# A change to a kernel

A Trainium2 kernel in Tile. Each change is traced through the code before it is run; then its result is given, and at the end why.

## The inputs

From the reference program:

~~~python
D_MODEL = 1024
BATCH = 1
SEQ = 2048
DEPTH = 1
GLA_HEADS = 4
GLA_DK = 64
GLA_DV = 128
GLA_GATE_RANK = 16
GLA_GATE_TAU = 16.0
GLA_CHUNK = 64
GLA_QK = GLA_HEADS * GLA_DK
GLA_V = GLA_HEADS * GLA_DV
ATTN_HEADS = 8
ATTN_HEAD_DIM = 64
ATTN_DIM = ATTN_HEADS * ATTN_HEAD_DIM
DILATED_PAIRS = ((128, 1), (512, 4), (2048, 16))
ATTN_BLOCK = 128
MIX_WIDTH = GLA_V + ATTN_DIM
IN_SPLITS = (GLA_QK, GLA_QK, GLA_V, GLA_V, GLA_GATE_RANK, ATTN_DIM, ATTN_DIM, ATTN_DIM)
IN_WIDTH = sum(IN_SPLITS)
D_FF = 2816
CONV_WIDTH = 3
N_MOD = 6
EPS = 1e-6
kernel_name = "hybrid_gla_dilated_attn_convffn_block"
_drawn_inputs = setup_inputs
def setup_inputs(seed: int = 0) -> dict:
    key = jax.random.key(seed)
    ks = jax.random.split(key, 17)
    f32 = jnp.float32
    L = DEPTH
    def nrm(k, shape, scale):
        return jax.random.normal(k, shape, f32) * scale
    return {
        "x": nrm(ks[0], (BATCH, SEQ, D_MODEL), 1.0),
        "c": nrm(ks[1], (BATCH, D_MODEL), 1.0),
        "w_ada": nrm(ks[2], (L, D_MODEL, N_MOD * D_MODEL), 0.5 * D_MODEL ** -0.5),
        "b_ada": nrm(ks[3], (L, N_MOD * D_MODEL), 0.02),
        "norm1_g": 1.0 + nrm(ks[4], (L, D_MODEL), 0.02),
        "w_in": nrm(ks[5], (L, D_MODEL, IN_WIDTH), D_MODEL ** -0.5),
        "gla_w_gate": nrm(ks[6], (L, GLA_GATE_RANK, GLA_QK), GLA_GATE_RANK ** -0.5),
        "gla_b_gate": nrm(ks[7], (L, GLA_QK), 0.02),
        "gla_norm_g": 1.0 + nrm(ks[8], (L, GLA_DV), 0.02),
        "q_norm_g": 1.0 + nrm(ks[9], (L, ATTN_HEAD_DIM), 0.02),
        "k_norm_g": 1.0 + nrm(ks[10], (L, ATTN_HEAD_DIM), 0.02),
        "w_out": nrm(ks[11], (L, MIX_WIDTH, D_MODEL), MIX_WIDTH ** -0.5),
        "norm2_g": 1.0 + nrm(ks[12], (L, D_MODEL), 0.02),
        "w_up": nrm(ks[13], (L, D_MODEL, 2 * D_FF), D_MODEL ** -0.5),
        "conv_w": nrm(ks[14], (L, CONV_WIDTH, 2 * D_FF), CONV_WIDTH ** -0.5),
        "conv_b": nrm(ks[15], (L, 2 * D_FF), 0.02),
        "w_down": nrm(ks[16], (L, D_FF, D_MODEL), D_FF ** -0.5),
    }
def setup_inputs(seed=0):
    import zlib
    import numpy as np
    out = dict(_drawn_inputs(seed))
    spreads = {}
    factors = {'norm1_g': 8.0,
     'gla_b_gate': 8.0,
     'gla_norm_g': 8.0,
     'q_norm_g': 8.0,
     'k_norm_g': 8.0,
     'norm2_g': 8.0,
     'conv_b': 8.0}
    for name, (base, spread) in spreads.items():
        noise = np.random.default_rng([zlib.crc32(name.encode()), seed]).standard_normal(out[name].shape)
        drawn = base * np.exp(spread * noise) if base else spread * noise
        out[name] = __import__('jax').numpy.asarray(drawn.astype(out[name].dtype))
    for name, factor in factors.items():
        out[name] = (out[name] * factor).astype(out[name].dtype)
    return out
~~~

## The kernel

This version passes the check below. Parts that the changes do not touch are left out, as marked.

~~~python
import math
from contextlib import ExitStack
import numpy as np
import concourse.bass as bass
import concourse.tile as tile
from concourse import mybir
from concourse.masks import make_identity
F32 = mybir.dt.float32
F32R = mybir.dt.float32r
U32 = mybir.dt.uint32
AF = mybir.ActivationFunctionType
ALU = mybir.AluOpType
AX = mybir.AxisListType
PSUM = bass.MemoryType.PSUM
DRAM = bass.MemoryType.DRAM
P = 128
T = 512
NCH = 4
KD = 8
NF = 22
EPS = 1e-6
BIG = 1e30
GATE = 6
FIRST = (0, 1, 2, 3)
LEAD = 1
ORDER0 = "g0 g1 g2 g3 V0 q0 q1 W0 q2 q3 V1 q4 q5 q6 q7 W1".split()
ORDER = "W0 V0 q0 q1 q2 g0 q3 V1 q4 g1 q5 q6 g2 q7 g3 W1".split()
CONST_COLS = {}
TC = dict(schedule_with_timeline_sim=True)
# ... lines 30 to 33 left out
    def win(t, d):
        far = np.where(half == 0, -P, 64)[:, None] + np.arange(64)[None, :]
        mid = np.broadcast_to(np.arange(-64, 64)[None, :], (P, P))
        rel = t[:, None] - np.concatenate([far, mid, far], 1)
        b = np.where((rel >= 0) & (rel <= P), -float(d) * rel, -BIG)
        return np.concatenate([b, np.where(half[:, None] == 0, -BIG, b[:, 0:64])], 1)
# ... lines 40 to 64 left out
def mask_table():
    p = np.arange(P) % 32
    q = np.arange(32)
    ms = []
    for s in (16, 8, 4, 2, 1):
        same = p[:, None] // (2 * s) == q[None, :] // (2 * s)
        ms.append(same & (p[:, None] % (2 * s) < s) & (q[None, :] % (2 * s) >= s))
    return np.ascontiguousarray(np.concatenate(ms, 1).astype(np.uint32))
def scale_table():
    h = 2 * np.arange(4)[None, :] + np.arange(P)[:, None] // 64
    return 0.125 * 2.0 ** (h + 1.0)
def sum_table():
    p = np.arange(P)
    blk = (p[:, None] // 64 == p[None, :] // 64) / 64.0
    tri = (p[:, None] <= p[None, :]) / 16.0
    return np.ascontiguousarray(np.concatenate([blk, tri], 1).astype(np.float32))
CONSTS = const_table()
SUMS = sum_table()
MASKS = mask_table()
TABS = (KD, KD, 48, 1, 1, 132, 44, 4)
def beside(a, na, b, nb):
    acc = 0.0
    done = object()
    for _ in b:
        acc += na / nb
        while acc >= 1.0:
            acc -= 1.0
            if next(a, done) is done:
                acc = -1e9
    for _ in a:
        pass
def along(a, na, b, nb):
    acc = 0.0
    done = object()
    for _ in b:
        acc += na / nb
        while acc >= 1.0:
            acc -= 1.0
            if next(a, done) is done:
                acc = -1e9
        yield
    for _ in a:
        pass
def chain(*gs):
    for g in gs:
        yield from g
class K:
    def __init__(self, tc, A, ctx):
        self.tc, self.nc, self.A, self.ctx = tc, tc.nc, A, ctx
        pool = lambda name, bufs, **kw: ctx.enter_context(tc.tile_pool(name=name, bufs=bufs, **kw))
# ... lines 115 to 123 left out
        self.at = pool("at", 1)
# ... lines 125 to 130 left out
    def cload(self, name, shape, dt=F32):
        t = self.const.tile(list(shape), dt, name=name + "_sb")
        self.loads.append(self.nc.sync.dma_start(t, self.A[name]))
        return t
    def C(self, name):
        o, n = CONST_COLS[name]
        return self.ct[:, o:o + n]
    def pa(self, name="psa"):
        return self.psa.tile([P, T], F32, name="psa")
    def pg(self):
        return self.psg.tile([P, T], F32, name="psg")
    @property
    def dq(self):
        return self.nc.gpsimd if self.planned else self.nc.sync
    def copy(self, out, in_):
        self.evac += 1
        if self.evac % 2:
            self.nc.scalar.copy(out, in_)
        else:
            self.nc.vector.tensor_copy(out, in_)
    def consts(self):
        nc, A = self.nc, self.A
        self.ct = self.const.tile(list(CONSTS.shape), F32, name="consts_sb")
# ... lines 154 to 156 left out
        self.halo = self.const.tile([P, 44, 2], F32, name="halo")
        raw = self.at.tile([P, T], F32, name="graw", tag="pt", bufs=5)
        self.gw = self.const.tile([96, 256], F32R, name="gw")
# ... lines 160 to 169 left out
        self.blk = self.const.tile([P, P], F32R, name="blk")
        self.tri = self.const.tile([P, P], F32R, name="tri")
        sums = self.at.tile([P, T], F32, name="sums", tag="pt", bufs=5)
# ... lines 173 to 175 left out
        self.st = self.const.tile([P, 4, P], F32, name="state")
        nc.vector.memset(self.st, 0.0)
        self.sb = []
        for i in range(2):
            t = self.const.tile([P, 4, P], F32, name=f"sbd{i}")
            nc.vector.memset(t, 0.0)
            self.sb.append(t)
    def scratch(self):
        d = lambda n, s: self.dr.tile(list(s), F32, name=n)
        self.D = []
        for c in range(NCH):
            self.D.append(dict(
                gq=d(f"gq{c}", [2, P, T]), gk=d(f"gk{c}", [2, P, T]), gv=d(f"gv{c}", [T, T]), rg=d(f"rg{c}", [T, T]),
                la=d(f"la{c}", [T, 256]),
                q=d(f"q{c}", [4, P, T]), qn=d(f"qn{c}", [4, P, T]), k=d(f"k{c}", [4, P, T]), kn=d(f"kn{c}", [4, P, T]), k4=d(f"k4{c}", [4, P, T]), v=d(f"v{c}", [4, T, P]),
                y=d(f"y{c}", [8, P, T]), x1=d(f"x1{c}", [8, P, T])))
    def wslot(self, src, n=1024):
        nc = self.nc
        raw = self.wraw.tile([P, 1088], F32, name="wraw")
        ld = self.dq.dma_start(raw[:, :n], src)
        if self.held:
            self.tie(ld, self.held.pop())
        hi = self.whi.tile([P, 1088], F32R, name="whi")
        lo = self.wlo.tile([P, 1088], F32R, name="wlo")
        nc.scalar.copy(hi[:, :n], raw[:, :n])
        nc.vector.tensor_tensor(lo[:, :n], raw[:, :n], hi[:, :n].bitcast(F32), op=ALU.subtract)
        return hi, lo
    def wblock(self, src, k, m):
        hi, lo = self.wslot(src, k * m)
        vh = hi[:, :k * m].rearrange("p (k m) -> p k m", k=k)
        vl = lo[:, :k * m].rearrange("p (k m) -> p k m", k=k)
        return [(vh[:, i], vl[:, i]) for i in range(k)]
# ... lines 208 to 221 left out
        def down(g):
            n = min(4, NF - 4 * g)
            yield from (("w_down", (4 * g + q,), n, 1024 // n) for q in range(n))
        def ffn(c):
            for g in range(6):
                for f in range(4 * g, min(4 * g + 4, NF)):
                    yield from (("w_up", (f + NF * half,), KD, P) for half in range(2))
                if g:
                    yield from down(g - 1)
            if c == NCH - 1:
                yield from down(5)
# ... lines 233 to 241 left out
    def weights(self, name, *idx, ahead=3):
        while len(self.wready) <= self.wpos + ahead and self.wleft:
            n, i, k, m = self.wleft.pop(0)
            self.wready.append(((n, i), self.wblock(self.A[n][i], k, m)))
        key, w = self.wready[self.wpos]
        assert key == (name, idx), (key, name, idx)
        self.wready[self.wpos] = None
        self.wpos += 1
        return w
    def mm3(self, ps, ws, hs, first=True, shared=False):
        nc = self.nc
        n = len(ws)
        for k in range(n):
            (wh, wl), (hh, hl) = ws[k], hs[k]
            nc.tensor.matmul(ps, wh, hh, start=first and k == 0, stop=False, skip_group_check=shared)
            nc.tensor.matmul(ps, wh, hl, start=False, stop=False, skip_group_check=shared)
            self.lastmm = nc.tensor.matmul(ps, wl, hh, start=False, stop=k == n - 1, skip_group_check=shared)
        self.hist.append((n, self.lastmm))
    def ada_setup(self):
        nc, c = self.nc, self.A["c"]
        self.cond = self.const.tile([P, 1024], F32, name="cond")
# ... lines 263 to 267 left out
        self.qgs = self.const.tile([P, 4], F32, name="qgs")
        self.kgs = self.const.tile([P, 1], F32, name="kgs")
        self.ones = self.const.tile([P, P], F32R, name="ones")
        nc.vector.memset(self.ones.bitcast(F32), 1.0 / 1024)
        self.eps = self.const.tile([P, 1], F32, name="eps")
        nc.vector.memset(self.eps, EPS)
        th = self.at.tile([P, 1024], F32, name="th", tag="v4", bufs=1)
        tanh = nc.scalar.activation(th, self.cond, AF.Tanh, scale=0.5)
        pre = nc.scalar.preload_act_table_set("natural_log_exp_and_others")
        self.tc.add_manual_dep(pre.ins, tanh.ins.name, mybir.DependencyInfo(mybir.DependencyClass.Sync, mybir.DependencyReason.DATA))
# ... lines 278 to 280 left out
        self.mod = self.const.tile([P, 48], F32, name="mod")
        self.G1 = self.const.tile([P, KD], F32, name="G1")
        self.G2 = self.const.tile([P, KD], F32, name="G2")
    def tie(self, inst, to):
        self.tc.add_manual_dep(inst.ins, to.ins.name, mybir.DependencyInfo(mybir.DependencyClass.Sync, mybir.DependencyReason.DATA))
    def after(self, inst):
        self.tc.add_manual_dep(inst.ins, self.gate_ins.ins.name, mybir.DependencyInfo(mybir.DependencyClass.Sync, mybir.DependencyReason.DATA))
    def soon(self, inst, n=20):
        for m, mm in reversed(self.hist):
            n -= m
            if n < 0:
                break
        self.tc.add_manual_dep(inst.ins, mm.ins.name, mybir.DependencyInfo(mybir.DependencyClass.Sync, mybir.DependencyReason.DATA))
    def ada_load(self, b, raws, q=None):
        n = 1024 // len(raws)
        for i, raw in enumerate(raws):
            (q or self.nc.sync).dma_start(raw, self.A["w_ada"][b][:, i * n:(i + 1) * n])
        return b, raws
    def ada(self, b, raws):
        n = 1024 // len(raws)
        m = self.mod[:, b:b + 1]
        for i, raw in enumerate(raws):
            self.last = self.nc.vector.tensor_tensor_reduce(raw, raw, self.cond[:, i * n:(i + 1) * n], 0.5, m if i else self.ba[:, b:b + 1], ALU.mult, ALU.add, m)
        self.ada_end(b)
    def ada_end(self, b):
        nc = self.nc
        m = self.mod[:, b:b + 1]
        for j, G, g in ((1, self.G1, self.n1), (4, self.G2, self.n2)):
            if b // KD == j:
                k = b % KD
                nc.vector.scalar_tensor_tensor(G[:, k:k + 1], m, 1.0, g[:, k:k + 1], op0=ALU.add, op1=ALU.mult)
    def ada_late(self):
# ... lines 313 to 316 left out
        for n in range(len(parts) + 2):
            if n < len(parts):
                b, j = parts[n]
                raw = self.gp.tile([P, T], F32, name="wada", tag=("ghi", "glo")[j])
# ... lines 321 to 324 left out
            if n >= 2:
# ... lines 326 to 328 left out
                self.tc.add_manual_dep(t.ins, self.lastmm.ins.name, mybir.DependencyInfo(mybir.DependencyClass.Sync, mybir.DependencyReason.DATA))
# ... lines 330 to 332 left out
    def load_x(self, c):
        xs = []
        for k in range(KD):
            t = self.xp.tile([P, T], F32, name="x")
            self.dq.dma_start(t, self.A["xT"][c, k])
            xs.append(t)
        return xs
    def newton(self, y, v, n):
        nc = self.nc
        t = self.gp.tile([P, T], F32, name="nwt", tag="ghi")[:, :n]
        nc.vector.scalar_tensor_tensor(t, v, self.eps[:, 0:1], y, op0=ALU.add, op1=ALU.mult)
        nc.vector.tensor_tensor(t, t, y, op=ALU.mult)
        nc.vector.scalar_tensor_tensor(y, t, -3.0, y, op0=ALU.add, op1=ALU.mult)
    def norm_stats(self, src, step=False):
        acc = None
        for k in range(KD):
            acc = self.square(acc, src(k))
        return self.norm_end(acc, step)
    def square(self, acc, x, sq=None):
        nc = self.nc
        if sq is None:
            sq = self.tmp.tile([P, T], F32, name="sq", bufs=3)
        nc.scalar.activation(sq, x, AF.Square)
        if acc is None:
            acc = self.tmp.tile([P, T], F32, name="rstd", bufs=2)
            nc.vector.tensor_copy(acc, sq)
        else:
            nc.vector.tensor_tensor(acc, acc, sq, op=ALU.add)
        return acc
    def norm_end(self, acc, step=False, split=False, more=()):
        nc = self.nc
        ms = self.pa()
        if split:
            hi, lo = (self.tmp.tile([P, T], F32R, name="sq", bufs=3) for _ in range(2))
# ... lines 367 to 373 left out
        rstd = self.tmp.tile([P, T], F32, name="rstd", bufs=2)
        nc.scalar.activation(rstd, ms, AF.Ln, bias=self.eps)
        nc.scalar.activation(rstd, rstd, AF.Exp, scale=-0.5)
        if step:
            t = self.tmp.tile([P, T], F32, name="sq", bufs=3)
# ... lines 379 to 382 left out
        return rstd
    def norm_mod(self, src, rstd, G, sh, keep=False):
        return [self.norm_mod1(src(k), k, rstd, G, sh, keep) for k in range(KD)]
    def norm_mod1(self, x, k, rstd, G, sh, keep=False):
        nc = self.nc
        t = self.tmp.tile([P, T], F32, name="sq", bufs=3) if keep else x
        nc.vector.scalar_tensor_tensor(t, x, G[:, k:k + 1], rstd, op0=ALU.mult, op1=ALU.mult)
        hi = self.hp.tile([P, T], F32R, name="hhi")
        nc.scalar.activation(hi, t, AF.Identity, bias=sh[:, k:k + 1])
        lo = self.hp.tile([P, T], F32R, name="hlo")
        nc.vector.scalar_tensor_tensor(lo, t, sh[:, k:k + 1], hi.bitcast(F32), op0=ALU.add, op1=ALU.subtract)
        return hi, lo
    def norm_mod0(self, x, k, rstd, G, sh):
        nc = self.nc
        nc.vector.scalar_tensor_tensor(x, x, G[:, k:k + 1], rstd, op0=ALU.mult, op1=ALU.mult)
        hi = self.hp.tile([P, T], F32R, name="hhi")
        nc.scalar.activation(x, x, AF.Identity, bias=sh[:, k:k + 1])
        nc.scalar.copy(hi, x)
        lo = self.hp.tile([P, T], F32R, name="hlo")
        nc.vector.tensor_tensor(lo, x, hi.bitcast(F32), op=ALU.subtract)
        return hi, lo
    def proj(self, c, hs, hook=None, done=()):
        nc, A, D = self.nc, self.A, self.D[c]
        put_off = c == NCH - 1
        def stage(tag=None):
            if tag:
                return self.up.tile([P, T], F32, name="stg", tag=tag)
            return self.xp.tile([P, T], F32, name="stg", tag="x")
        def chan(b):
            w = self.weights("w_ch", b)
            ps = self.pg()
            self.mm3(ps, w, hs)
            return ps
        def qk(b):
            ps = done[4 + b] if 4 + b in done else chan(4 + b)
            sq = self.gp.tile([P, T], F32, name="sq", tag="ghi")
            nc.scalar.activation(sq, ps, AF.Square)
            sh, sl = (self.gp.tile([P, T], F32R, name="sqr", tag="glo") for _ in range(2))
# ... lines 421 to 433 left out
            o4 = self.up.tile([P, T], F32, name="o4", tag="y0")
# ... lines 435 to 438 left out
            else:
                nc.vector.tensor_copy(o4.rearrange("p (r m) -> p r m", r=4), o.rearrange("p (m r) -> p r m", r=4))
                self.dq.dma_start(D["k4"][b % 4], o4)
                o16 = self.up.tile([P, T], F32, name="o16", tag="y1")
# ... lines 443 to 445 left out
        def glaqk(b):
            s = stage()
            scale = 0.125 if b < 2 else 1.0
            if c == 0 and b < LEAD:
                nc.vector.tensor_tensor(s, done[b], self.rstd0, op=ALU.mult)
                nc.scalar.activation(s, s, AF.Identity, scale=scale, bias=self.shw[:, b:b + 1])
            else:
                nc.scalar.activation(s, done[b] if b in done else chan(b), AF.Copy, scale=scale)
            self.dq.dma_start(D["gq" if b < 2 else "gk"][b % 2], s)
            yield
        gl = self.at.tile([P, 4, 16], F32, name="gl", bufs=1)
# ... lines 457 to 517 left out
        def stores(g):
            for i, _ in enumerate(g):
                if late and i == 0:
                    next(late.pop(), None)
                yield
# ... lines 523 to 528 left out
    def gate(self, c, gl):
# ... lines 530 to 533 left out
        glr = self.at.tile([P, T], F32R, name="glr", tag="pt", bufs=5)
# ... lines 535 to 540 left out
        for a in range(2):
# ... lines 542 to 546 left out
            t = self.up.tile([P, T], F32, name="gt", tag="y1")
# ... lines 548 to 556 left out
    def gla(self, c, a):
        nc, D = self.nc, self.D[c]
        t2 = lambda name, bufs=1: self.at.tile([P, T], F32, name=name, tag=name, bufs=bufs)
        tk = slice(a * 256, a * 256 + 256)
        gt = self.at.tile([P, NCH, T], F32, name="kt", bufs=2)
# ... lines 562 to 567 left out
        gx = self.at.tile([P, 1536], F32, name="sx", bufs=2)
        gv, rg = gx[:, 0:1024], [gx[:, 1024:1536], self.at.tile([P, T], F32, name="rg1", bufs=2)]
# ... lines 570 to 572 left out
        lh, ll = (self.at.tile([P, T], F32R, name=n, tag="pt", bufs=5) for n in ("lh", "ll"))
# ... lines 574 to 584 left out
        def scores(pair):
            for e in range(2):
                sp = self.pa()
                R = slice(64 * e, 64 * e + 64)
                for o, (kh, qh, lvl) in zip((0, 256), pair):
                    m, w = {64: ([0], 64), 32: ([0, 64], 32)}.get(lvl, ([0, 32, 64, 96], 32))
                    for n in range(4):
                        for j in m:
                            k0 = n * P + j
                            q0 = k0 + (w if lvl >= 32 else 0)
                            nc.tensor.matmul(sp[j:j + w, o + n * w:o + (n + 1) * w], kh[R, k0:k0 + w], qh[R, q0:q0 + w], start=True, stop=True)
                for o, (kh, qh, lvl) in zip((0, 256), pair):
                    src = sp[:, o:o + P].rearrange("p (n q) -> p n q", q=32)
                    if lvl == 64:
                        off.append(sp[:, o:o + 256])
                    elif lvl == 32:
                        for j in (0, 64):
                            nc.scalar.copy(a32[j:j + 32, e], src[j:j + 32])
                    elif lvl:
                        i = (16, 8, 4, 2, 1).index(lvl)
                        nc.vector.copy_predicated(av[:, e], self.mk[:, i * 32:(i + 1) * 32][:, None, :].to_broadcast([P, 4, 32]), src)
                    else:
                        nc.vector.tensor_tensor(av[:, e], src, self.C("id32")[:, None, :].to_broadcast([P, 4, 32]), op=ALU.mult)
        def prep(s):
            n = T // (2 * s)
            bv = b.rearrange("p (n t) -> p n t", n=n)
            df, qh = t2("pt", 5), t2("pt", 5)
            dv = df.rearrange("p (n t) -> p n t", n=n)
            nc.vector.tensor_tensor(dv, bv, bv[:, :, s - 1:s].to_broadcast([P, n, 2 * s]), op=ALU.subtract)
            nc.scalar.activation(dv[:, :, 0:s], dv[:, :, 0:s], AF.Exp, scale=-1.0)
            nc.scalar.activation(dv[:, :, s:], dv[:, :, s:], AF.Exp)
            nc.vector.tensor_tensor(qh, gq, df, op=ALU.mult)
            nc.vector.tensor_tensor(df, gk, df, op=ALU.mult)
            return df, qh, s
        first = (gk, gq, 0)
# ... lines 620 to 652 left out
        ss = self.at.tile([P, 2, 4], F32, name="gss", bufs=2)
        jk = t2("pt", 5)
        os = []
        for s in range(2):
            sb = self.sb[s]
            o = self.pa()
            for hd in range(4):
# ... lines 660 to 662 left out
                nc.tensor.matmul(o[:, hd * P:(hd + 1) * P], sb[:, hd], gv[:, s * T + hd * P:s * T + (hd + 1) * P], start=False, stop=True)
            up = self.pa()
            for hd in range(4):
                h, e = hd // 2, hd % 2
                nc.tensor.matmul(up[64 * e:64 * e + 64, h * P:(h + 1) * P], ke[:, (h * 2 + s) * P + 64 * e:(h * 2 + s) * P + 64 * e + 64], gv[:, s * T + hd * P:s * T + (hd + 1) * P], start=True, stop=True)
            for hd in range(4):
                h, e = hd // 2, hd % 2
                r = slice(64 * e, 64 * e + 64)
                last = h * 256 + s * P + P - 1
                nc.vector.scalar_tensor_tensor(self.st[r, hd], self.st[r, hd], eb[r, last:last + 1], up[r, h * P:(h + 1) * P], op0=ALU.mult, op1=ALU.add)
            for hd in range(4):
                nc.scalar.activation(jk[:, hd * P:(hd + 1) * P], o[:, hd * P:(hd + 1) * P], AF.Square, accum_out=ss[:, s, hd:hd + 1])
            os.append(o)
            yield
        nc.scalar.activation(ss, ss, AF.Ln, bias=self.eps, scale=1.0 / P)
        nc.scalar.activation(ss, ss, AF.Exp, scale=-0.5)
        ys = []
# ... lines 680 to 685 left out
        for s in range(2):
            ps = self.pa()
            for hd in range(4):
                nc.tensor.transpose(ps[:, hd * P:(hd + 1) * P], ys[s][:, hd * P:(hd + 1) * P], self.C("id"))
            st = t2("stage", 2)
            self.copy(st, ps)
            nc.sync.dma_start(D["y"][0:4].rearrange("h p n -> p h n")[:, :, (2 * a + s) * P:(2 * a + s + 1) * P], st.rearrange("p (h n) -> p h n", h=4))
        yield
    def attn_first(self, c, hp):
        nc, D = self.nc, self.D
        kt = self.at.tile([P, NCH, T], F32, name="kt", bufs=2)
        for i in range(c + 1):
            nc.sync.dma_start(kt[:, i], D[i]["k"][hp])
        qf = self.at.tile([P, T], F32, name="qf", tag="stage", bufs=2)
        nc.sync.dma_start(qf, D[c]["q"][hp])
        return kt, qf
    def attn(self, c, hp, ready):
# ... lines 703 to 705 left out
        qn = self.at.tile([P, T], F32, name="qn", tag="pt", bufs=5)
        nc.sync.dma_start(qn, D[c]["qn"][hp])
        kw = self.at.tile([P, 13 * P], F32, name="kw", tag="kt", bufs=2)
# ... lines 709 to 715 left out
        v1 = self.at.tile([P, 8, P], F32, name="v1", bufs=1)
        m1, f1 = v1[:, 0:4], v1[:, 4:8].rearrange("p i (h n) -> p i h n", h=2)
        vc, vp = D[c]["v"][hp], D[c - 1]["v"][hp] if c else None
        if c:
            nc.sync.dma_start(m1[0:64, 0], vp[448:512])
            nc.sync.dma_start(m1[64:P, 0], vc[0:64])
        else:
            nc.sync.dma_start(m1[:, 0], vc[0:P])
        nc.sync.dma_start(m1[:, 1:4], vc[64:448].rearrange("(b p) n -> p b n", p=P))
        for R, N in ((slice(0, 64), slice(0, 64)), (slice(64, P), slice(64, P))):
            b = vc.rearrange("(b h p) n -> h p b n", h=2, p=64)[:, :, :, N]
            nc.sync.dma_start(f1[R, 1:4, 0], b[0][:, 0:3])
            nc.sync.dma_start(f1[R, 0 if c else 1:4, 1], b[1][:, 0 if c else 1:4])
            if c:
                nc.sync.dma_start(f1[R, 0, 0], vp[384:448, N])
        yield
        md = self.at.tile([P, 2, 2, 3, 4], F32, name="md", bufs=2)
        mx, dn = md[:, 0], md[:, 1]
        s16 = [self.at.tile([P, T], F32, name="s16", bufs=2) for _ in range(2)]
        H = [slice(0, 64), slice(64, P)]
        def scores(q, key, first, bias, out, g):
            ps = [[self.pa(), self.pa()] for _ in range(2)]
            at = lambda i, hh, z, n: ps[i // 2][hh][:, i % 2 * 256 + z:i % 2 * 256 + z + n]
            for i in range(4):
                for z in range(2):
                    for hh in range(2):
                        if first(i):
                            runs = ((0, P, 0),)
                        elif hh == z:
                            runs = ((64, P, 64 * hh), (192 * z, 64, P - P * hh))
                        else:
                            runs = ((64 * z, 192, 0),)
                        for k0, n, o in runs:
                            nc.tensor.matmul(at(i, hh, o, n)[H[z]], q(H[hh], i, z), key(H[hh], i, k0, n), start=True, stop=True, skip_group_check=True)
            for i in range(4):
                for hh in range(2):
                    lo, n = span(i, hh, first)
                    o, b = out[:, i, lo:lo + n], bias[:, 64 - 64 * hh:256 - 64 * hh]
                    a = at(i, hh, 0, n)
                    if first(i):
                        o, a = (t.rearrange("p (a n) -> p a n", a=2) for t in (o, a))
                        b = bias.rearrange("p (a n) -> p a n", n=64)[:, 2::2]
                    TTR(o, a, b, mx[:, hh, g, i:i + 1])
        span = lambda i, hh, first: (256 * hh, P) if first(i) else (192 * hh, 192)
        TTR = lambda out, i0, i1, acc: nc.vector.tensor_tensor_reduce(out, i0, i1, 1.0, -3.0e38, ALU.add, ALU.max, acc)
        def soft(t, hh, g, i, lo, hi):
            h = 2 * hp + hh
            nc.scalar.activation(t[:, lo:hi], t[:, lo:hi], AF.Exp, bias=nm[:, hh, g, i:i + 1], scale=2.0 ** -(h + 1), accum_out=dn[:, hh, g, i:i + 1])
        nm = self.at.tile([P, 2, 3, 4], F32, name="nm", bufs=2)
        slp = self.C("slp")[:, 24 * hp:24 * hp + 24].rearrange("p (a g i) -> p a g i", a=2, g=3)
        def turn(n, b0, part, to):
            ps = self.pa()
            for i in range(b0, 4):
                nc.tensor.transpose(ps[:n, i * P:(i + 1) * P], part(i), self.C("id"))
            self.copy(to, ps[:n, b0 * P:].rearrange("p (r n) -> p r n", n=P))
        def turns(t, first):
            for k in range(3):
                n = slice(k * P, (k + 1) * P)
                b0 = sum(map(first, range(4))) if k == 1 else 0
                if b0 < 4:
                    turn(P, b0, lambda i: t[:, i, n], t[:, b0:, n])
        def exps(g, part):
            nc.vector.scalar_tensor_tensor(nm[:, :, g], mx[:, :, g], -1.0, slp[:, :, g], op0=ALU.mult, op1=ALU.mult)
            for hh in range(2):
                for i in range(4):
                    soft(*part(hh, i))
        pss = [self.pa(), self.pa()]
        for r4 in range(4):
            for j in range(4):
                for hh in range(2):
                    r = 4 * j + r4
                    nc.tensor.matmul(pss[hh][32 * j:32 * j + 32, r4 * nk:(r4 + 1) * nk], qf[H[hh], P * r4 + j:P * (r4 + 1):4], kt[H[hh], 0:c + 1, 32 * r:32 * r + 32], start=True, stop=True, skip_group_check=True)
        for hh in range(2):
            for r4 in range(4):
                TTR(s16[hh][:, r4 * nk:(r4 + 1) * nk], pss[hh][:, r4 * nk:(r4 + 1) * nk], self.C("b16")[:, P - nk:P], mx[:, hh, 0, r4:r4 + 1])
        v16 = self.at.tile([P, 16, P], F32, name="v16", tag="kt", bufs=2)
# ... lines 792 to 794 left out
        s4, sn = (self.at.tile([P, 4, 384], F32, name="sx", bufs=2) for _ in range(2))
        z4 = lambda i: not c
        z1 = lambda i: not (c or i)
        off = lambda first, i: P if first(i) else 0
        scores(lambda R, r, z: qf[R, r * P + 64 * z:r * P + 64 * z + 64],
               lambda R, r, k0, n: k4[R, r].rearrange("p w m -> p (w m)")[:, k0 + off(z4, r):k0 + off(z4, r) + n], z4, self.C("b4"), s4, 1)
        exps(0, lambda hh, i: (s16[hh], hh, 0, i, i * nk, (i + 1) * nk))
        yield
        scores(lambda R, b, z: qn[R, b * P + 64 * z:b * P + 64 * z + 64],
               lambda R, b, k0, n: k1[R, b * P + k0 + off(z1, b):b * P + k0 + off(z1, b) + n], z1, self.C("b1"), sn, 2)
        ends = lambda i, hh, first: (lambda lo, n: (lo, lo + n))(*span(i, hh, first))
        exps(1, lambda hh, i: (s4[:, i], hh, 1, i, *ends(i, hh, z4)))
        v4 = self.at.tile([P, 8, P], F32, name="v4", bufs=1)
        m4, f4 = v4[:, 0:4], v4[:, 4:8].rearrange("p i (h n) -> p i h n", h=2)
        by4 = lambda v: v.rearrange("(m r) n -> m r n", r=4)
        if c:
            nc.sync.dma_start(m4[0:64], by4(vp)[64:P])
            nc.sync.dma_start(m4[64:P], by4(vc)[0:64])
            for R, N in ((slice(0, 64), slice(0, 64)), (slice(64, P), slice(64, P))):
                nc.sync.dma_start(f4[R, :, 0], by4(vp)[0:64, :, N])
                nc.sync.dma_start(f4[R, :, 1], by4(vc)[64:P, :, N])
        else:
            nc.sync.dma_start(m4, by4(vc))
        yield
        exps(2, lambda hh, i: (sn[:, i], hh, 2, i, *ends(i, hh, z1)))
        if hp < 3:
            ready.append(self.attn_first(c, hp + 1))
        mv = md.rearrange("p q h g r -> p (q h) g r")[:, :, 2]
        x4 = [P, 4, 4, 4]
        xm = self.at.tile(x4, F32, name="xm", bufs=2)
        nc.vector.tensor_tensor(xm, mv[:, :, None, :].to_broadcast(x4), self.C("s1")[:, None, :, None].to_broadcast(x4), op=ALU.mult)
        yield
        ps = self.pa()
        nc.tensor.matmul(ps[:, 0:64], self.C("x1"), xm.rearrange("p a r b -> p (a r b)"), start=True, stop=True)
        m4d = md.rearrange("p q h g r -> p (q h) g r")[:, :, 1]
        nc.tensor.matmul(ps[:, 64:80], self.C("h4"), m4d, start=True, stop=True, skip_group_check=True)
        xm = self.at.tile(x4, F32, name="xm", bufs=2)
        nc.vector.tensor_tensor(xm, ps[:, 0:64].rearrange("p (a r b) -> p a r b", r=4, b=4), self.C("s4")[:, None, None, :].to_broadcast(x4), op=ALU.mult)
        nc.vector.tensor_reduce(mv, xm, AX.X, ALU.add)
        nc.vector.tensor_copy(m4d, ps[:, 64:80].rearrange("p (a r) -> p a r", r=4))
        M = self.at.tile([P, 2, 4], F32, name="M", bufs=2)
        nc.vector.tensor_reduce(M, mx.rearrange("p h g r -> p h r g"), AX.X, ALU.max)
        f = self.at.tile([P, 2, 3, 4], F32, name="f", bufs=2)
# ... lines 838 to 840 left out
        nc.vector.tensor_tensor(dn, dn, f, op=ALU.mult)
        nc.vector.tensor_reduce(M, dn.rearrange("p h g r -> p h r g"), AX.X, ALU.add)
        nc.vector.reciprocal(M, M)
        nc.vector.tensor_tensor(f, f, M[:, :, None, :].to_broadcast([P, 2, 3, 4]), op=ALU.mult)
        x2 = [P, 2, 4, 4]
        xm = self.at.tile(x4, F32, name="xm", bufs=2)[:, 0:2]
        nc.vector.tensor_tensor(xm, f[:, :, 2][:, :, None, :].to_broadcast(x2), self.C("s4")[:, None, :, None].to_broadcast(x2), op=ALU.mult)
        for hh in range(2):
            turn(nk, 0, lambda i: s16[hh][:, i * nk:(i + 1) * nk], s16[hh][:nk].rearrange("p (r n) -> p r n", n=P))
        yield
        ps = self.pa()
        nc.tensor.matmul(ps[:, 0:32], self.C("x4"), xm.rearrange("p a b r -> p (a b r)"), start=True, stop=True)
        nc.tensor.matmul(ps[:, 32:40], self.C("p4"), f[:, :, 1], start=True, stop=True, skip_group_check=True)
        nc.vector.tensor_copy(f[:, :, 1], ps[:, 32:40].rearrange("p (a r) -> p a r", r=4))
        def scale(t, g, first):
            for hh in range(2):
                for i in range(4):
                    lo, hi = ends(i, hh, first)
                    nc.vector.tensor_scalar(t[:, i, lo:hi], t[:, i, lo:hi], f[:, hh, g, i:i + 1], None, op0=ALU.mult)
        scale(s4, 1, z4)
        xm = self.at.tile(x4, F32, name="xm", bufs=2)[:, 0:2]
        nc.vector.tensor_tensor(xm, ps[:, 0:32].rearrange("p (a b r) -> p a b r", b=4, r=4), self.C("s1")[:, None, None, :].to_broadcast(x2), op=ALU.mult)
        nc.vector.tensor_reduce(f[:, :, 2], xm, AX.X, ALU.add)
        scale(sn, 2, z1)
        def weigh(out, g):
            t = self.at.tile([P, T], F32, name="pt", tag="pt", bufs=5)
            v = lambda t: t.rearrange("p (r h n) -> p r h n", r=4, h=2)
            nc.vector.tensor_tensor(v(t), v(out), f[:, :, g].rearrange("p h r -> p r h")[:, :, :, None].to_broadcast([P, 4, 2, 64]), op=ALU.mult)
            return t
        cols = lambda r4, hh: slice((2 * r4 + hh) * 64, (2 * r4 + hh + 1) * 64)
        turns(s4, z4)
        yield
        turns(sn, z1)
        yield
        O16 = self.pa()
        for hh in range(2):
            for r4 in range(4):
                for j in range(4):
                    nc.tensor.matmul(O16[32 * j:32 * j + 32, cols(r4, hh)], s16[hh][:nk, r4 * P + 32 * j:r4 * P + 32 * j + 32], v16[:nk, 4 * j + r4, H[hh]], start=True, stop=True, skip_group_check=True)
        O = self.pa()
        first = [True, True]
        def add(hh, out, lhsT, rhs):
            nc.tensor.matmul(out, lhsT, rhs, start=first[hh], stop=False, skip_group_check=True)
            first[hh] = False
        o4 = lambda hh, r4: O[H[hh]].rearrange("p (j r h l) -> p r h l j", j=4, r=4, h=2)[:, r4]
        o1 = lambda hh, b: O[H[hh]].rearrange("p (r b h l) -> p b h l r", r=16, b=4, h=2)[:, b]
        for o, t, vm in ((o4, s4, m4), (o1, sn, m1)):
            for i in range(4):
                for hh in range(2):
                    add(hh, o(hh, i), vm[:, i, H[hh]], t[:, i, 256 * hh:256 * hh + P])
        for o, t, vf, only in ((o4, s4, f4, z4), (o1, sn, f1, z1)):
            for i in range(4):
                for z in range(2):
                    for hh in range(2):
                        if not only(i):
                            add(hh, o(hh, i)[:, z], vf[H[hh], i, z], t[H[hh], i, P + 64 * z:P + 64 * z + 64])
        acc = weigh(O16, 0)
        yield
        O16 = self.pa()
        for r4 in range(4):
            nc.tensor.transpose(O16[:, r4 * P:(r4 + 1) * P], acc[:, r4 * P:(r4 + 1) * P], self.C("id"))
        st = self.at.tile([P, T], F32, name="stage", bufs=2)
        nc.scalar.copy(st.rearrange("p (l j r) -> p r j l", j=4, r=4), O16.rearrange("p (r j l) -> p r j l", r=4, j=4))
        nc.vector.tensor_tensor(st.rearrange("p (l r) -> p r l", r=16), O.rearrange("p (r l) -> p r l", r=16), st.rearrange("p (l r) -> p r l", r=16), op=ALU.add)
        nc.sync.dma_start(D[c]["y"][4 + hp], st)
        yield
    def mix(self, c):
        for a in range(2):
            yield from self.gla(c, a)
        ready = []
        for hp in range(4):
            yield from self.attn(c, hp, ready)
    def outproj(self, c):
        nc, A = self.nc, self.A
        hs = []
        for k in range(KD):
            t = self.tmp.tile([P, T], F32, name="sq", bufs=3)
            ld = self.dq.dma_start(t, self.D[c]["y"][k])
            self.soon(ld)
            if c or k > 5:
                hi, lo = (self.hp.tile([P, T], F32R, name=n) for n in ("hhi", "hlo"))
            elif k == 5:
                hi, lo = (self.up.tile([P, T], F32R, name=n, tag=n) for n in ("y0", "y1"))
            else:
                hi, lo = (self.gp.tile([P, T], F32R, name=n, tag=n) for n in ("ghi", "glo"))
            nc.scalar.copy(hi, t)
            nc.vector.tensor_tensor(lo, t, hi.bitcast(F32), op=ALU.subtract)
            hs.append((hi, lo))
        x1 = self.load_x(c)
        for cb in range(KD):
            ps = self.pg()
            self.mm3(ps, self.weights("w_out", cb), hs)
            nc.vector.scalar_tensor_tensor(x1[cb], ps, self.mod[:, 16 + cb:17 + cb], x1[cb], op0=ALU.mult, op1=ALU.add)
            yield
        self.x1[c] = x1
        rstd = self.norm_stats(lambda k: x1[k], not c)
        yield from self.tail
        self.h2[c] = self.norm_mod(lambda k: x1[k], rstd, self.G2, self.mod[:, 24:32], True)
    def ffn(self, c):
        nc, A = self.nc, self.A
# ... lines 941 to 943 left out
        for gi, grp in enumerate(groups + [None]):
            gs = []
            if grp is not None:
                for f in grp:
                    ys = []
                    for half in range(2):
# ... lines 950 to 952 left out
                        y = self.up.tile([P, T], F32, name=f"y{half}")
                        nc.scalar.activation(y, ps, AF.Identity, bias=self.cb[:, b:b + 1], scale=self.cw[:, 2, b:b + 1])
                        nc.vector.scalar_tensor_tensor(y[:, 1:], ps[:, :T - 1], self.cw[:, 1, b:b + 1], y[:, 1:], op0=ALU.mult, op1=ALU.add)
                        nc.vector.scalar_tensor_tensor(y[:, 2:], ps[:, :T - 2], self.cw[:, 0, b:b + 1], y[:, 2:], op0=ALU.mult, op1=ALU.add)
                        if c > 0:
                            nc.vector.scalar_tensor_tensor(y[:, :1], self.halo[:, b, 1:2], self.cw[:, 1, b:b + 1], y[:, :1], op0=ALU.mult, op1=ALU.add)
                            nc.vector.scalar_tensor_tensor(y[:, :2], self.halo[:, b], self.cw[:, 0, b:b + 1], y[:, :2], op0=ALU.mult, op1=ALU.add)
                        if c < NCH - 1:
                            nc.scalar.copy(self.halo[:, b], ps[:, T - 2:])
                        ys.append(y)
                        yield
                    th = self.up.tile([P, T], F32, name="th", bufs=1)
# ... lines 965 to 967 left out
                    ghi = self.gp.tile([P, T], F32R, name="ghi", tag="ghi")
                    nc.scalar.copy(ghi, ys[1])
                    glo = self.gp.tile([P, T], F32R, name="glo", tag="glo")
# ... lines 971 to 979 left out
    def down(self, c, gj, pgs):
# ... lines 981 to 984 left out
        for q in range(1024 // cols):
            w = self.weights("w_down", gj * 4 + q)
            for cc in range(cols // P):
# ... lines 988 to 990 left out
                if gj == 5 and defer:
                    x1 = self.up.tile([P, T], F32, name="x1", tag=f"y{cb % 2}")
# ... lines 993 to 1001 left out
    def run(self):
# ... lines 1003 to 1008 left out
        two = self.at.tile([P, 2048], F32, name="w0", tag="kt", bufs=2)
        ring = self.at.tile([P, 2048], F32, name="ring", tag="kt", bufs=2)
        ws, rows = [two[:, 0:1024], two[:, 1024:2048]], []
        sx = lambda: self.at.tile([P, 1536], F32, name="sx", bufs=2)
        s0, s1 = sx(), sx()
        homes = [[s0[:, 0:1024]], [s1[:, 0:1024]], [self.at.tile([P, T], F32, name="rg1", bufs=2) for _ in range(2)], [s0[:, 1024:], s1[:, 1024:]],
                 [ring[:, 0:1024]], [ring[:, 1024:]], [self.at.tile([P, 1024], F32, name="wada", tag="v4", bufs=1)], [self.wlo.tile([P, 1088], F32, name="wlo")[:, 0:1024]]]
        for k in range(KD):
# ... lines 1017 to 1019 left out
            if k < 5:
                raws = [self.gp.tile([P, T], F32, name="wada", tag=t) for t in ("ghi", "glo")]
            else:
                raws = [sx()[:, 0:1024] if k < 7 else self.wlo.tile([P, 1088], F32, name="wlo")[:, 0:1024]]
            if k < len(FIRST):
                if k > 1:
                    ws.append(self.whi.tile([P, 1088], F32, name="whi")[:, 0:1024])
# ... lines 1027 to 1032 left out
        sqs = [self.tmp.tile([P, T], F32, name="sq", bufs=3) for _ in range(5, KD)]
# ... lines 1034 to 1037 left out
        def products(k, bs, x):
            for b in bs:
                w = ws[FIRST.index(b)][:, k * P:(k + 1) * P]
                self.lastmm = nc.tensor.matmul(done[b], w, x, start=k == 0, stop=k == KD - 1, skip_group_check=True)
        for k in range(KD):
            self.ada(*rows[k][0])
            g = self.at.tile([P, T], F32, name="xg", tag=("pt", "s16", "stage")[(k > 4) + (k > 6)], bufs=5 if k < 5 else 2)
# ... lines 1045 to 1059 left out
        self.shw = self.const.tile([P, LEAD], F32, name="shw")
        nc.vector.tensor_scalar(self.shw, ps[:, 0:LEAD], 0.125, None, op0=ALU.mult)
        self.consts()
        def src(c):
            def f(k):
                t = self.tmp.tile([P, T], F32, name="sq", bufs=3)
                ld = self.dq.dma_start(t, self.A["xT"][c, k])
                if c == 1:
                    self.after(ld)
                return t
            return f
# ... lines 1071 to 1073 left out
        def begin(c):
            hs.append(self.norm_mod(src(c), rstd[c], self.G1, self.mod[:, 0:8]))
        def proj(c):
            yield from self.proj(c, hs.pop(), (lambda: begin(c + 1)) if c < 3 else None, () if c else done)
        def stats(c):
            acc = None
            xs = [src(c)(0)]
            yield
            for k in range(KD):
                if k + 1 < KD:
                    xs.append(src(c)(k + 1))
                yield
                acc = self.square(acc, xs[k], xs[k])
            yield
            rstd[c] = self.norm_end(acc, split=True)
            yield
        def ahead(c):
            return along(stats(c), 11, proj(c - 1), 18)
# ... lines 1092 to 1100 left out
def pack_blocks(w, cols):
    Kk, N = w.shape
    return w.reshape(Kk // P, P, N // cols, cols).transpose(2, 1, 0, 3).reshape(N // cols, P, (Kk // P) * cols)
def pack_down(w):
    out = []
    for g in range(6):
        n = 4 if g < 5 else 2
        out.append(pack_blocks(w[g * 512:g * 512 + n * P], 1024 // n))
    return np.concatenate(out)
def pack_tok(x):
    return x.T.reshape(KD, P, NCH, T).transpose(2, 0, 1, 3)
def colv(v):
    return v.reshape(-1, P).T
# ... lines 1114 to 1131 left out
def kernel(**inputs):
# ... lines 1133 to 1136 left out
    A = {n: nc.dram_tensor(f"in_{n}_dram", a.shape, mybir.dt.from_np(a.dtype), kind="ExternalInput").ap() for n, a in arrs.items()}
    A["outT"] = nc.dram_tensor("out_0_dram", (NCH, KD, P, T), F32, kind="ExternalOutput").ap()
# ... lines 1139 to 1145 left out
~~~

## The check

Each version is built for the chip and then run in the instruction-level simulator with its race detector on. The run must end, and the outputs must be finite and agree with the reference within bounds. A version can fail by a data race, a semaphore race, a deadlock, NaN or inf, wrong values, a read of memory that it has not written, or a refusal by the build. The simulator fills memory that was never written with NaN and refuses most reads of bytes that still belong to an earlier tile. Tile gives a tile its slot at its first write; tiles of one tag take their slots in the order in which the code first writes them, while other ready work may be reordered; a deadlock over slots is found when the kernel is built. The race detector takes semaphore waits and drains, with what follows from them, as order. Queue order serves between TensorE's matmuls and transposes, except in the row-tile case below; on another engine it does not order a compute instruction's write after an earlier compute instruction's read, whatever the distance. It also counts as data races, when nothing orders them, two engines on one PSUM bank and 32-partition quadrant, reads included; two matmuls from different row tiles of one tiling mode into one bank and quadrant; and two Pool instructions in which different Q7 cores both read or both write the same 16 partitions, the cores being counted from each operand's start partition. A wait on an engine's compute instruction covers its earlier compute instructions. Most reads of SBUF or PSUM bytes last written under another tensor's name are refused, padding included.

## Change 1, to the kernel above

~~~diff
--- before.py
+++ after.py
@@ -722,7 +722,7 @@
         else:
             nc.sync.dma_start(m1[:, 0], vc[0:P])
         nc.sync.dma_start(m1[:, 1:4], vc[64:448].rearrange("(b p) n -> p b n", p=P))
-        for R, N in ((slice(0, 64), slice(0, 64)), (slice(64, P), slice(64, P))):
+        for R, N in ((slice(0, 64), slice(64, P)), (slice(64, P), slice(0, 64))):
             b = vc.rearrange("(b h p) n -> h p b n", h=2, p=64)[:, :, :, N]
             nc.sync.dma_start(f1[R, 1:4, 0], b[0][:, 0:3])
             nc.sync.dma_start(f1[R, 0 if c else 1:4, 1], b[1][:, 0 if c else 1:4])
@@ -741,22 +741,24 @@
                     for hh in range(2):
                         if first(i):
                             runs = ((0, P, 0),)
-                        elif hh == z:
-                            runs = ((64, P, 64 * hh), (192 * z, 64, P - P * hh))
+                        elif place(hh, g) == z:
+                            runs = ((64, P, 64 * z), (192 * z, 64, P - P * z))
                         else:
                             runs = ((64 * z, 192, 0),)
                         for k0, n, o in runs:
                             nc.tensor.matmul(at(i, hh, o, n)[H[z]], q(H[hh], i, z), key(H[hh], i, k0, n), start=True, stop=True, skip_group_check=True)
             for i in range(4):
                 for hh in range(2):
-                    lo, n = span(i, hh, first)
-                    o, b = out[:, i, lo:lo + n], bias[:, 64 - 64 * hh:256 - 64 * hh]
+                    lo, n = span(i, hh, first, g)
+                    b0 = 64 - 64 * place(hh, g)
+                    o, b = out[:, i, lo:lo + n], bias[:, b0:b0 + 192]
                     a = at(i, hh, 0, n)
                     if first(i):
                         o, a = (t.rearrange("p (a n) -> p a n", a=2) for t in (o, a))
                         b = bias.rearrange("p (a n) -> p a n", n=64)[:, 2::2]
                     TTR(o, a, b, mx[:, hh, g, i:i + 1])
-        span = lambda i, hh, first: (256 * hh, P) if first(i) else (192 * hh, 192)
+        place = lambda hh, g: hh if g == 1 else 1 - hh
+        span = lambda i, hh, first, g: (256 * place(hh, g), P) if first(i) else (192 * place(hh, g), 192)
         TTR = lambda out, i0, i1, acc: nc.vector.tensor_tensor_reduce(out, i0, i1, 1.0, -3.0e38, ALU.add, ALU.max, acc)
         def soft(t, hh, g, i, lo, hi):
             h = 2 * hp + hh
@@ -802,8 +804,8 @@
         yield
         scores(lambda R, b, z: qn[R, b * P + 64 * z:b * P + 64 * z + 64],
                lambda R, b, k0, n: k1[R, b * P + k0 + off(z1, b):b * P + k0 + off(z1, b) + n], z1, self.C("b1"), sn, 2)
-        ends = lambda i, hh, first: (lambda lo, n: (lo, lo + n))(*span(i, hh, first))
-        exps(1, lambda hh, i: (s4[:, i], hh, 1, i, *ends(i, hh, z4)))
+        ends = lambda *a: (lambda lo, n: (lo, lo + n))(*span(*a))
+        exps(1, lambda hh, i: (s4[:, i], hh, 1, i, *ends(i, hh, z4, 1)))
         v4 = self.at.tile([P, 8, P], F32, name="v4", bufs=1)
         m4, f4 = v4[:, 0:4], v4[:, 4:8].rearrange("p i (h n) -> p i h n", h=2)
         by4 = lambda v: v.rearrange("(m r) n -> m r n", r=4)
@@ -816,7 +818,7 @@
         else:
             nc.sync.dma_start(m4, by4(vc))
         yield
-        exps(2, lambda hh, i: (sn[:, i], hh, 2, i, *ends(i, hh, z1)))
+        exps(2, lambda hh, i: (sn[:, i], hh, 2, i, *ends(i, hh, z1, 2)))
         if hp < 3:
             ready.append(self.attn_first(c, hp + 1))
         mv = md.rearrange("p q h g r -> p (q h) g r")[:, :, 2]
@@ -855,7 +857,7 @@
         def scale(t, g, first):
             for hh in range(2):
                 for i in range(4):
-                    lo, hi = ends(i, hh, first)
+                    lo, hi = ends(i, hh, first, g)
                     nc.vector.tensor_scalar(t[:, i, lo:hi], t[:, i, lo:hi], f[:, hh, g, i:i + 1], None, op0=ALU.mult)
         scale(s4, 1, z4)
         xm = self.at.tile(x4, F32, name="xm", bufs=2)[:, 0:2]
@@ -879,21 +881,23 @@
                     nc.tensor.matmul(O16[32 * j:32 * j + 32, cols(r4, hh)], s16[hh][:nk, r4 * P + 32 * j:r4 * P + 32 * j + 32], v16[:nk, 4 * j + r4, H[hh]], start=True, stop=True, skip_group_check=True)
         O = self.pa()
         first = [True, True]
-        def add(hh, out, lhsT, rhs):
+        def add(o, hh, out, lhsT, rhs):
             nc.tensor.matmul(out, lhsT, rhs, start=first[hh], stop=False, skip_group_check=True)
             first[hh] = False
         o4 = lambda hh, r4: O[H[hh]].rearrange("p (j r h l) -> p r h l j", j=4, r=4, h=2)[:, r4]
         o1 = lambda hh, b: O[H[hh]].rearrange("p (r b h l) -> p b h l r", r=16, b=4, h=2)[:, b]
-        for o, t, vm in ((o4, s4, m4), (o1, sn, m1)):
+        for o, t, vm, g in ((o4, s4, m4, 1), (o1, sn, m1, 2)):
             for i in range(4):
                 for hh in range(2):
-                    add(hh, o(hh, i), vm[:, i, H[hh]], t[:, i, 256 * hh:256 * hh + P])
-        for o, t, vf, only in ((o4, s4, f4, z4), (o1, sn, f1, z1)):
-            for i in range(4):
-                for z in range(2):
+                    c0 = 256 * place(hh, g)
+                    add(o, hh, o(hh, i), vm[:, i, H[hh]], t[:, i, c0:c0 + P])
+        for i in range(4):
+            for z in range(2):
+                for o, t, vf, only, g in ((o4, s4, f4, z4, 1), (o1, sn, f1, z1, 2)):
                     for hh in range(2):
+                        R = H[place(hh, g)]
                         if not only(i):
-                            add(hh, o(hh, i)[:, z], vf[H[hh], i, z], t[H[hh], i, P + 64 * z:P + 64 * z + 64])
+                            add(o, hh, o(hh, i)[:, z], vf[R, i, z], t[R, i, P + 64 * z:P + 64 * z + 64])
         acc = weigh(O16, 0)
         yield
         O16 = self.pa()
~~~

### Trace

1. The hunks, in order.
- `f1` load: the partition half `R` now takes the other head's columns `N` of `v`. It touches tile `v1`.
- `scores`, runs: `hh == z` becomes `place(hh, g) == z`, with offsets from `z`. It touches the four PSUM tiles `ps[i // 2][hh]`.
- `scores`, `TTR`: `span` takes `g`, and the bias starts at `b0`. It touches `s4`, `sn`, `mx`.
- `place` is new: `hh` for g = 1, `1 - hh` for g = 2. `span` uses it.
- `ends`, both `exps` calls and `scale` pass `g`.
- `add` gains an unused argument `o`. The middle products read `t` at `c0`.
- The far products are reordered, with `i` and `z` outermost, and use rows `R = H[place(hh, g)]`. All write the one PSUM tile `O`.

2. Do the names and calls resolve? `place` and `span` are lambdas bound before the first call of `scores`. All three callers of `ends` pass four arguments, matching `span(i, hh, first, g)`. Only g = 1 and g = 2 reach `place`. For g = 1, `place` is `hh`, and inside the `elif` z equals hh, so `64 * z`, `P - P * z`, `b0` and `span` equal the old values. The `s4` path through `scores`, `exps` and `scale` is therefore the same as before.

3. Scores for g = 2, not first. Key columns are F0 = 0:64, mid = 64:192, F1 = 192:256. Write p = place(hh, 2).
- p = 0 (hh = 1), z = 0: runs (64,128,0) and (0,64,128) give [mid, F0].
- p = 0, z = 1: run (64,192,0) gives [mid, F1].
- p = 1 (hh = 0), z = 1: runs (64,128,64) and (192,64,0) give [F1, mid].
- p = 1, z = 0: run (0,192,0) gives [F0, mid].
So p = 0 holds [mid, far] and p = 1 holds [far, mid], and all 192 columns are written on both halves `H[z]` before `TTR` reads `at(i, hh, 0, 192)`. `win` builds `[far, mid, far]`. `b0` is 64 for p = 0 (columns 64:256, [mid, far]) and 0 for p = 1 (columns 0:192, [far, mid]), which fits. The PSUM tile and the operand rows `H[hh]` still follow hh, so each score bank is written from one row tile only.

4. Layout of `sn[:, i]`, 384 columns. Head 1 now writes 0:192 and head 0 writes 192:384. For `first(i)` (c = 0, i = 0) head 1 writes 0:128 and head 0 writes 256:384; the bias `[:, 2::2]` does not depend on the head. `soft` keeps `scale=2.0 ** -(h + 1)`, `nm[:, hh, ...]` and `dn[:, hh, ...]` by head and takes its columns from `ends`. `scale` pairs `f[:, hh, g, i]` with the same columns. Writer and readers agree on every range.

5. `turns(sn, z1)` transposes three blocks. Block 0 is the mid part of place 0 and block 2 the mid part of place 1. Block 1 (128:256) is [far of place 0, far of place 1], so after the transpose rows 0:64 belong to place 0 and rows 64:128 to place 1. For c = 0, `b0 = 1` skips the unwritten block at i = 0, whose range 128:256 has not moved. The middle product reads `c0 = 256 * place`, which is 256 for head 0 and 0 for head 1, against `vm[:, i, H[hh]]`. That is the right head on both operands.

6. Far values. Head 0 at g = 2 has `R = H[1]`, rows 64:128. The load pairs `slice(64, P)` with `N = slice(0, 64)`, which is head 0's columns. Head 1 has rows 0:64, loaded with columns 64:128. The `f4` loads are unchanged and g = 1 keeps `R = H[hh]`. The same bytes of `f1` are written as before. At c = 0 the unwritten index i = 0 is skipped by `if not only(i)`. Both operands start on the same partition `R`, and the output starts at 0 or 64, which is legal. The arithmetic is consistent with the old version.

7. Written-bits of `O`. `start=first[hh]` is still set only on the first middle product of each head, i = 0 of `o4`. These write partitions 0:64 and 64:128, different quadrants. Reordering the later additions changes only rounding.

8. Row tiles into `O`. `O = self.pa()` is [128, 512] fp32, 2048 bytes a partition, one bank. Each far product contracts over 64 rows and writes 64 partitions. The Trainium skill, "TensorE: Matmul & The Clock Gate", states that the tile row comes from the operands' start partition and the tile column from the output's. Before the change, the far products of row tile 0 wrote only `O[0:64]` and those of row tile 64 only `O[64:128]`, so no quadrant saw two 64-row tiles.

9. The new order for c ≥ 1, i = 0, z = 0:
- g = 1, hh = 0: rows 0:64 into `O[0:64]`.
- g = 1, hh = 1: rows 64:128 into `O[64:128]`.
- g = 2, hh = 0: rows 64:128 into `O[0:64]`.
- g = 2, hh = 1: rows 0:64 into `O[64:128]`.
The first and third matmuls are both 64×64 tiles, from row tiles 0 and 64, and both write quadrants 0 and 1 of one bank. The second and fourth do the same on quadrants 2 and 3. The pattern repeats on all eight (i, z) trips, through i = 3, z = 1.

10. For c = 0, `z4` is always true, so no g = 1 far product is issued. `z1` skips i = 0. For i = 1 to 3, row tile 64 writes only `O[0:64]` and row tile 0 only `O[64:128]`. Each quadrant sees one 64-row tile, and the middle products use all 128 rows, another tiling mode. Chunk 0 is clean, and the pair first appears at c = 1, hp = 0.

11. Does anything order the pair? The Trainium skill, "PSUM — Partial Sum Buffer", states that different row tiles may not access one bank at the same time and that software must synchronise them; it also reports a collision error or wrong sums when they do. No `tie`, `add_manual_dep` or drain stands in the loop, and `add` ignores `o`. Tile gives two TensorE instructions into one tile queue order only, which the check does not accept across row tiles. The waits that these matmuls can carry are on the `turns` copies and the `f1` and `f4` loads. None of those producers follows a far product into `O`, so none supplies order. Splitting columns does not help either, since the rule is per bank and quadrant. The suspicion holds.

12. Remaining places. No tile, tag, `bufs` value or shape changes, so space and slot order are as before. Lines 703 to 705, 709 to 715, 792 to 794, 838 to 840 and most of `const_table` are left out; the finding does not rest on them.

13. Weighing. Steps 2 to 7 find the values, operands and reads sound. The one fault is in steps 9 and 11: matmuls from row tiles 0 and 64 of one tiling mode write the same quadrants of the bank of `O` with only queue order between them. It is present on every schedule from c = 1 on, and the run meets it before outputs are compared. The forecast is a data race on PSUM, at the `add` of `vf[R, i, z]` for g = 2 in chunk 1.

Verdict before the run: it fails with a data race (chance of passing: 5 in 100).

### Result

The version failed with a data race.

~~~text
PsumBankConflict: PSUM bank conflict (core 0): PE WRITE(psa_10223) and the earlier PE WRITE(psa_10223) both use PSUM bank 5, partitions 0-31, and nothing orders them: the earlier instruction is PE instruction #5530 and engine PE is only synchronized with PE instructions through #5480. PSUM collision: two Tensor Engine matmuls from different row tiles (stationary operands at SBUF partitions 0 and 64, tiling mode 64x64) write the same PSUM bank quadrant (partitions 0-63 and 0-63) without ordering. The PE array runs different row tiles of one tiling mode concurrently; on trn2 this is NRT error 1004 (PSUM_COLLISION) at 4 or more fp32 columns per matmul and silently wrong sums at 1-2 columns.
Prior Instruction I-10240 :  PE Matmult wait:S[DMAHW2_49]>=304 out=[dt.float32@psa_10223_set:[[512, 64], [1, 16], [128, 4]]] in=[dt.float32@sx_9809_set+128:[[1536, 64], [1, 64]], dt.float32@v4_9945_set+512:[[1024, 64], [1, 64]]] start_tensor_calc=False stop_tensor_calc=False tile_size=(64, 64) tile_position=(0, 0) 
Current Instruction I-10242 :  PE Matmult wait:S[Activation_49]>=920 out=[dt.float32@psa_10223_set:[[512, 64], [1, 4], [32, 16]]] in=[dt.float32@sx_9810_set+98432:[[1536, 64], [1, 64]], dt.float32@v1_9634_set+66048:[[1024, 64], [1, 64]]] start_tensor_calc=False stop_tensor_calc=False tile_size=(64, 64) tile_position=(64, 0) 
~~~

## Trying a fix

Step 9 found this fault and step 11 its missing order. #5530 (I-10240) is the g = 1 product of `sx_9809` and `v4_9945`, row tile 0; I-10242 is the g = 2 product of `sx_9810` and `v1_9634`, row tile 64; both write `psa_10223`. A repair can order them or give each g its own bank; separate banks keep the new loop order.

~~~diff
--- before.py
+++ after.py
@@ -880,11 +880,11 @@
                 for j in range(4):
                     nc.tensor.matmul(O16[32 * j:32 * j + 32, cols(r4, hh)], s16[hh][:nk, r4 * P + 32 * j:r4 * P + 32 * j + 32], v16[:nk, 4 * j + r4, H[hh]], start=True, stop=True, skip_group_check=True)
-        O = self.pa()
-        first = [True, True]
+        O, On = self.pa(), self.pa()
+        begun = set()
         def add(o, hh, out, lhsT, rhs):
-            nc.tensor.matmul(out, lhsT, rhs, start=first[hh], stop=False, skip_group_check=True)
-            first[hh] = False
+            nc.tensor.matmul(out, lhsT, rhs, start=(o, hh) not in begun, stop=False, skip_group_check=True)
+            begun.add((o, hh))
         o4 = lambda hh, r4: O[H[hh]].rearrange("p (j r h l) -> p r h l j", j=4, r=4, h=2)[:, r4]
-        o1 = lambda hh, b: O[H[hh]].rearrange("p (r b h l) -> p b h l r", r=16, b=4, h=2)[:, b]
+        o1 = lambda hh, b: On[H[hh]].rearrange("p (r b h l) -> p b h l r", r=16, b=4, h=2)[:, b]
         for o, t, vm, g in ((o4, s4, m4, 1), (o1, sn, m1, 2)):
             for i in range(4):
@@ -906,5 +906,6 @@
         st = self.at.tile([P, T], F32, name="stage", bufs=2)
         nc.scalar.copy(st.rearrange("p (l j r) -> p r j l", j=4, r=4), O16.rearrange("p (r j l) -> p r j l", r=4, j=4))
-        nc.vector.tensor_tensor(st.rearrange("p (l r) -> p r l", r=16), O.rearrange("p (r l) -> p r l", r=16), st.rearrange("p (l r) -> p r l", r=16), op=ALU.add)
+        for o in (O, On):
+            nc.vector.tensor_tensor(st.rearrange("p (l r) -> p r l", r=16), o.rearrange("p (r l) -> p r l", r=16), st.rearrange("p (l r) -> p r l", r=16), op=ALU.add)
         nc.sync.dma_start(D[c]["y"][4 + hp], st)
         yield
~~~

Each quadrant of `O` and of `On` now sees one 64-row tile. The four middle products per head write all 512 columns of each bank, so the start flag per (o, hh) and the final reads are sound, at c = 0 too. The new risk is one more live `psa` tile, with the pool's `bufs` not printed; `weigh` frees the first `O16` before the second needs a slot, so at most three need be live here. A pass is likely. Chance of passing: 88 in 100.

The patched version passed the check.

The pass confirms that the separate banks remove the race and that the sums agree; the patched version was not run on a chip. The patch cures the fault: `place`, the `f1` load and the new loop order stay, and no wait is added between the far products. It gives up one more `psa` bank while `O` and `On` are live, and adds one more `tensor_tensor` into `st`.

## Why change 1 failed

The rule that decides the case is in the message and in the Trainium skill, "PSUM — Partial Sum Buffer": different row tiles of one tiling mode may not access one bank and quadrant at once, and software must order them. In the kernel before the change `H[hh]` chose both operand rows and output partitions, so each quadrant saw one 64-row tile.

A chip would be harmed: message and skill page both give error 1004 at 4 or more fp32 columns, and these outputs have 16 × 4 = 64 (not run on a chip).

The trace in hindsight. Steps 9 and 11 decided it, and both hold. The `v4` operand of a 64x64 product confirms c ≥ 1, since `z4` skips those at c = 0; the message does not print c or hp, so c = 1, hp = 0 is likely. The patched version keeps `place`, the `f1` load and the score layout, which supports steps 3 to 6 in the simulator. Step 3 took `b1` to be built by `win`, a line left out, and step 11 took Tile's queue-only ordering from outside the printed code; the message bears out the latter.

To carry over. When a change moves the operands or the PSUM output of a matmul that uses a 32-row or 64-row tile, list for each bank and quadrant the row tiles that write it. Where two row tiles of one tiling mode write the same one, give them different banks or quadrants, or order them with a semaphore wait or a drain.
